# A change to a kernel

A Trainium2 kernel in raw Bass. Each change is traced through the code before it is run; then its result is given, and at the end why.

## The inputs

From the reference program:

~~~python
D_MODEL = 1024
BATCH = 1
SEQ = 256
DEPTH = 1
CHUNK = 64
DN_HEADS = 4
DN_DK = 128
DN_DV = 128
CONV_K = 4
SB_HEADS = 8
SB_DH = 64
SB_BLOCK = 128
N_EXPERTS = 16
N_GROUPS = 4
EXPERTS_PER_GROUP = N_EXPERTS // N_GROUPS
TOP_K = 2
D_FF_EXPERT = 512
LN_EPS = 1e-5
RMS_EPS = 1e-6
DEEPNORM_ALPHA = (2 * DEPTH) ** 0.25
DEEPNORM_BETA = (8 * DEPTH) ** -0.25
DN_WIDTH = DN_HEADS * DN_DK
DN_VWIDTH = DN_HEADS * DN_DV
SB_WIDTH = SB_HEADS * SB_DH
IN_WIDTHS = (DN_WIDTH, DN_WIDTH, DN_VWIDTH, DN_VWIDTH, DN_HEADS, DN_HEADS,
             SB_WIDTH, SB_WIDTH, SB_WIDTH, D_MODEL, D_MODEL)
D_IN = sum(IN_WIDTHS)
kernel_name = 'hybrid_deltanet_stickbreaking_grouped_moe'
_drawn_inputs = setup_inputs
def setup_inputs(seed: int = 0) -> dict:
    key = jax.random.key(seed)
    ks = jax.random.split(key, 20)
    f32 = jnp.float32
    def nrm(k, shape, scale):
        return jax.random.normal(k, shape, f32) * scale
    conv_ch = 2 * DN_WIDTH + DN_VWIDTH
    dt = jnp.exp(jax.random.uniform(ks[4], (DEPTH, DN_HEADS), f32, math.log(1e-3), math.log(1e-1)))
    return {
        'x': nrm(ks[0], (BATCH, SEQ, D_MODEL), 1.0),
        'w_in': nrm(ks[1], (DEPTH, D_MODEL, D_IN), D_MODEL ** -0.5),
        'conv_w': nrm(ks[2], (DEPTH, CONV_K, conv_ch), CONV_K ** -0.5),
        'dn_a_log': jnp.log(jax.random.uniform(ks[3], (DEPTH, DN_HEADS), f32, 1.0, 16.0)),
        'dn_dt_bias': dt + jnp.log(-jnp.expm1(-dt)),
        'dn_norm_w': 1.0 + nrm(ks[5], (DEPTH, DN_DV), 0.02),
        'p_a': nrm(ks[6], (DEPTH, DN_VWIDTH, D_MODEL), DN_VWIDTH ** -0.5),
        'p_b': nrm(ks[7], (DEPTH, SB_WIDTH, D_MODEL), SB_WIDTH ** -0.5),
        'w_out': nrm(ks[8], (DEPTH, D_MODEL, D_MODEL), DEEPNORM_BETA * D_MODEL ** -0.5),
        'ln1_g': 1.0 + nrm(ks[9], (DEPTH, D_MODEL), 0.02),
        'ln1_b': nrm(ks[10], (DEPTH, D_MODEL), 0.02),
        'w_router': nrm(ks[11], (D_MODEL, N_EXPERTS), D_MODEL ** -0.5),
        'router_bias': nrm(ks[12], (N_EXPERTS,), 0.01),
        'w_gate': nrm(ks[13], (DEPTH, N_EXPERTS, D_MODEL, D_FF_EXPERT), D_MODEL ** -0.5),
        'w_up': nrm(ks[14], (DEPTH, N_EXPERTS, D_MODEL, D_FF_EXPERT), D_MODEL ** -0.5),
        'w_down': nrm(ks[15], (DEPTH, N_EXPERTS, D_FF_EXPERT, D_MODEL), DEEPNORM_BETA * D_FF_EXPERT ** -0.5),
        'ln2_g': 1.0 + nrm(ks[16], (DEPTH, D_MODEL), 0.02),
        'ln2_b': nrm(ks[17], (DEPTH, D_MODEL), 0.02),
    }
def setup_inputs(seed=0):
    import zlib
    import numpy as np
    out = dict(_drawn_inputs(seed))
    spreads = {}
    factors = {'dn_norm_w': 4.445, 'ln2_g': 2.859, 'ln2_b': 2.874}
    for name, (base, spread) in spreads.items():
        noise = np.random.default_rng([zlib.crc32(name.encode()), seed]).standard_normal(out[name].shape)
        drawn = base * np.exp(spread * noise) if base else spread * noise
        out[name] = jnp.asarray(drawn.astype(out[name].dtype))
    for name, factor in factors.items():
        out[name] = (out[name] * factor).astype(out[name].dtype)
    return out
~~~

## The kernel

This version passes the check below. Parts that the changes do not touch are left out, as marked.

~~~python
from contextlib import ExitStack
import concourse.bass as bass
from concourse import mybir
import numpy as np
F32 = mybir.dt.float32
F32R = mybir.dt.float32r
I32 = mybir.dt.int32
ALU = mybir.AluOpType
ACT = mybir.ActivationFunctionType
AX_X = mybir.AxisListType.X
P = 128
D = 1024
KD = D // P
S = 256
TT = S // P
H = 4
U = TT * H
SH, DH = 8, 64
NE, NG, EPG = 16, 4, 4
# ... lines 20 to 27 left out
HALF = 2048
NSLOT = 4
NRAW = 8
LO_CUT = 1536
# ... lines 32 to 34 left out
STICK_UNIT = 12
# ... lines 36 to 40 left out
C_IDENT, C_TRIU, C_TRIL, C_ONES, C_NEG, C_LEV1 = (P * i for i in range(6))
# ... lines 42 to 70 left out
class Steps:
    def __init__(self, eng, sem):
        self.eng, self.sem, self.n = eng, sem, 0
    def then(self, ins):
        self.n += 1
        ins.then_inc(self.sem, 1)
        self.eng.wait_ge(self.sem, self.n)
def hybrid_moe_block(nc, consts, x, w_in, conv_w, dn_a_log, dn_dt_bias, dn_norm_w, p_a, p_b, w_out,
                     ln1_g, ln1_b, w_router, router_bias, w_gate, w_up, w_down, ln2_g, ln2_b, out):
    ctx = ExitStack()
    with ctx:
        def sem(name):
            return ctx.enter_context(nc.semaphore(name))
# ... lines 84 to 92 left out
        R_RAW, R_HI, R_LO = (region(NSLOT * 4 * HALF) for _ in range(3))
        R_X, R_QKV, R_CONV, R_Z = region(16 * KB), region(12 * KB), region(2 * H * (S + 4) * 4), region(4 * KB)
        R_SQ, R_SK, R_SV, R_GATE = region(4 * KB), region(4 * KB), region(4 * KB), region(16 * KB)
        R_B = [region(4 * KB) for _ in range(6)]
# ... lines 97 to 102 left out
        whi = place("whi", [P, NSLOT, HALF], R_HI, F32R)
        wlo = place("wlo", [P, NSLOT, HALF], R_LO, F32R)
# ... lines 105 to 107 left out
        xres = place("xres", [P, TT, D], R_X)
# ... lines 109 to 111 left out
        raw = place("raw", [P, 2, H, S + 4], R_CONV)
        L = place("L", [P, U, P], R_CONV)
        DEC = place("DEC", [P, U, P], R_CONV + 4 * KB)
        VB = place("VB", [P, U, P], R_CONV)
        KDEC = place("KDEC", [P, H, P], R_CONV + 4 * KB)
# ... lines 117 to 120 left out
        T = place("T", [P, U, P], R_B[1])
# ... lines 122 to 128 left out
        QKT = place("QKT", [P, U, P], R_B[5])
# ... lines 130 to 134 left out
        QS = place("QS", [P, H, P], R_B[3])
        VN = place("VN", [P, H, P], R_B[3] + 2 * KB)
        O = place("O", [P, U, P], R_B[4])
        OSQ = place("OSQ", [P, U, P], R_STICK)
        ON = place("ON", [P, U, P], R_B[0])
# ... lines 140 to 157 left out
        SEL = place("SEL", [P, 5, TT, P], R_GATE)
# ... lines 159 to 161 left out
        wr = place("wr", [P, KD, NE], R_SV + 2048)
# ... lines 163 to 174 left out
        def c(at, n=P):
            return cst[:, at:at + n]
        ident, triu, tril, ones, neg = (c(x_) for x_ in (C_IDENT, C_TRIU, C_TRIL, C_ONES, C_NEG))
# ... lines 178 to 187 left out
        ssq, rms = cols(U), cols(U)
# ... lines 189 to 197 left out
        psum = ctx.enter_context(nc.psum_tensor("psum", [P, 8, 512], F32))
        bank = [psum[:, i, :] for i in range(8)]
        def quads(t):
            return t.rearrange("p (k s) -> p k s", s=P)
        def quad(t, j):
            return t[:, j * P:(j + 1) * P]
        x_in = [sem(f"x_in{t}") for t in range(TT)]
        (ident_in, cst_in, small_in, ln1_in, ln2_in, wr_in, late_in, xres_in) = (sem(n) for n in (
            "ident_in", "cst_in", "small_in", "ln1_in", "ln2_in", "wr_in", "late_in", "xres_in"))
        raw_in = [sem(f"raw_in{i}") for i in range(NSLOT)]
        expert_in = [sem(f"expert_in{i}") for i in range(NRAW)]
        hi_done, lo_vector, lo_pool = sem("hi_done"), sem("lo_vector"), sem("lo_pool")
# ... lines 210 to 212 left out
        proj_a, proj_sb = sem("proj_a"), sem("proj_sb")
# ... lines 214 to 219 left out
        kk_psum, lq_sb, lt_psum, lt_sb, qkt_sb = (sem(n) for n in (
            "kk_psum", "lq_sb", "lt_psum", "lt_sb", "qkt_sb"))
        lev_mask, lev_y, lev_ysb, lev_p, lev_u, lev_tt, lev_t = (sem(n) for n in (
            "lev_mask", "lev_y", "lev_ysb", "lev_p", "lev_u", "lev_tt", "lev_t"))
        vk_psum, vb_sb = sem("vk_psum"), sem("vb_sb")
# ... lines 225 to 233 left out
        mix_psum, var1, rstd1, x1_sb, x1t_psum, x1t_sb = (sem(n) for n in ("mix_psum", "var1", "rstd1", "x1_sb", "x1t_psum", "x1t_sb"))
# ... lines 235 to 237 left out
        xg_psum, xgh_sb, xgl_sb, cur_sb, cg_sb = (sem(n) for n in ("xg_psum", "xgh_sb", "xgl_sb", "cur_sb", "cg_sb"))
        silu_sb, hid_sb, ht_psum, hth_sb, htl_sb = (sem(n) for n in ("silu_sb", "hid_sb", "ht_psum", "hth_sb", "htl_sb"))
        y_psum, yh_sb, yl_sb, sc_psum, sc_done = (sem(n) for n in ("y_psum", "yh_sb", "yl_sb", "sc_psum", "sc_done"))
        var2, rstd2, out_sb, out_done = sem("var2"), sem("rstd2"), sem("out_sb"), sem("out_done")
        bn_sem = sem("bn_sem")
        dve_steps, act_steps, pool_steps = sem("dve_steps"), sem("act_steps"), sem("pool_steps")
# ... lines 244 to 249 stand in the diff
        out_d = out.rearrange("b (t p) d -> (b t) p d", p=P)
        win_d, pa_d, pb_d, wout_d = (w.rearrange("l (k p) n -> (l p) k n", p=P) for w in (w_in, p_a, p_b, w_out))
        expert_d = [w_gate.rearrange("l e (p k) f -> (l e) p (k f)", k=KD),
                    w_up.rearrange("l e (p k) f -> (l e) p (k f)", k=KD),
                    w_down.rearrange("l e (p k) d -> (l e) p (k d)", k=KF)]
        def row(ap):
            return ap.partition_broadcast(P).rearrange("p a d -> p (a d)")
        def s4(t, n):
            return t[:, n % NSLOT, :].rearrange("p (k n) -> p k n", k=4)
        def s2(t, n):
            return t[:, n % NSLOT, :].rearrange("p (k n) -> p k n", k=2)
        def wait_split(eng, n, i=None):
            for lo_part in (lo_vector, lo_pool):
                eng.wait_ge(lo_part, (n + 1) + (0 if i is None else PASS * i))
        def raw_half(n):
            return wraw[:, n % NSLOT, :] if n < PRE else expert_raw[(n - PRE) % NRAW]
# ... lines 266 to 268 left out
        def unit_bank(u):
            return u % 4 if u < STICK_UNIT else u % 2
# ... lines 271 to 273 left out
        def _(sp):
            for t in range(TT):
                sp.dma_start(x0[:, t, :], x_d[t]).then_inc(x_in[t], 16)
            for n in range(PRE):
# ... lines 278 to 285 left out
                dst = s4(wraw, n) if n < PB0 else s2(wraw, n)
                sp.dma_start(dst, src).then_inc(raw_in[n % NSLOT], 16)
                if n == WO0:
                    sp.wait_ge(halves_used, 2 * NB)
                    for t in range(TT):
                        sp.dma_start(xres[:, t, :], x_d[t]).then_inc(xres_in, 16)
            def half_load(n, group):
                j, w = PASS_ORDER[(n - PRE) // 2]
                h = (n - PRE) % 2
                sp.dma_start(raw_half(n), expert_d[w][bass.ds(group * EPG + j, 1), :, h * HALF:(h + 1) * HALF]
# ... lines 296 to 303 left out
            for n in range(PRE + 1, PRE + PASS):
                if n >= PRE + NRAW:
                    wait_split(sp, n - NRAW)
                elif n >= PRE + NSLOT:
# ... lines 308 to 316 left out
            for t, half in [(t, half) for t in range(TT) for half in range(2)]:
                sp.wait_ge(out_sb, 2 * t + half + 1)
                hs_ = slice(half * 512, (half + 1) * 512)
# ... lines 320 to 322 left out
        def _(pe):
            mm, tr = nc.tensor.matmul, nc.tensor.transpose
            def mm3(o, wh, wl, vh, vl, start, stop):
                mm(o, wh, vh, start=start, stop=False)
                mm(o, wh, vl, start=False, stop=False)
                return mm(o, wl, vh, start=False, stop=stop)
# ... lines 329 to 334 left out
            for t in range(TT):
                pe.wait_ge(x_in[t], 16)
                for half in range(2):
                    for k in range(4):
                        last = tr(quad(bank[2 * t + half], k), quad(x0[:, t, :], 4 * half + k), ident)
                    last.then_inc(xt_psum, 1)
            keep_clock(20, idle[:, 0:P], idle[:, :], bank[7])
# ... lines 342 to 363 stand in the diff
                            last = mm3(o, xh[:, k, t], xl[:, k, t], s4(whi, n)[:, k % 4, :],
                                       s4(wlo, n)[:, k % 4, :], **fl)
                        final = sub == 1 or not channel_major
                        if final and part == 1 and k % 4 == 3:
                            last.then_inc(halves_used, 1)
                        elif final and part == 0 and k == KD - 1:
                            last.then_inc(proj_a, 1)
            def level_y(n):
                pe.wait_ge(lev_mask, n)
                for half in range(2):
                    pe.wait_ge(lev_t, 2 * (n - 1) + half + 1)
                    if n == 1:
                        pe.wait_ge(vb_sb, 1)
                    for j in range(4):
                        u = 4 * half + j
                        last = mm(quad(bank[4 + 2 * half], j), CM[:, u, :], T[:, u, :], start=True, stop=True)
                    last.then_inc(lev_y, 1)
            def level_p(n):
                for half in range(2):
                    pe.wait_ge(lev_ysb, 2 * (n - 1) + half + 1)
                    pe.wait_ge(lev_u, 2 * (n - 1) + half + 1)
                    for j in range(4):
                        u = 4 * half + j
                        last = mm(quad(bank[5 + 2 * half], j), Y[:, u, :], UT[:, u, :], start=True, stop=True)
                    last.then_inc(lev_p, 1)
            def level_t(n):
                for half in range(2):
                    pe.wait_ge(lev_u, 2 * n + half + 1)
                    for j in range(4):
                        u = 4 * half + j
                        last = tr(quad(bank[4 + 2 * half], j), UT[:, u, :], ident)
                    last.then_inc(lev_tt, 1)
            def scores(g):
                if g == 0:
                    pe.wait_ge(proj_sb, STICK_UNIT)
                else:
                    pe.wait_ge(obl_sb, g)
                for e in range(2):
                    rows = slice(e * DH, (e + 1) * DH)
# ... lines 403 to 414 left out
            def values(g):
                pe.wait_ge(s_att, g + 1)
                for e in range(2):
                    h = 2 * g + e
                    att = stick[:, 2, e, :]
                    o = bank[2][e * DH:(e + 1) * DH, :]
# ... lines 421 to 434 stand in the diff
            pe.wait_ge(wbal_sb, 1)
            for k in range(KD):
                last = mm3(bank[4][0:8, 0:S], wbah[:, k, :], wbal[:, k, :], xh[:, k, :], xl[:, k, :],
                           start=(k == 0), stop=(k == KD - 1))
            last.then_inc(ba_psum, 1)
            project(2, 0)
            pe.wait_ge(ba_sb, 1)
            for t in range(TT):
                last = tr(bank[4][:, S + t * 8:S + t * 8 + 8], baT[0:8, t * P:(t + 1) * P], cst[0:8, C_IDENT:C_IDENT + 8])
            last.then_inc(ba_psum, 1)
            project(2, 1)
            project(3, 0)
            project(3, 1)
# ... lines 448 to 452 left out
            project(4, 0)
            project(4, 1)
            pe.wait_ge(g_sb, 1)
            pe.wait_ge(rn_ln, 1)
            mm(bank[4][:, 0:U], triu, gg, start=True, stop=True)
            mm(bank[4][:, U:2 * U], ones, gg, start=True, stop=True).then_inc(gc_psum, 1)
            for u in range(U):
                last = mm(quad(bank[5 + u // 4], u % 4), GB[:, u, :], triu, start=True, stop=True)
            last.then_inc(gc_psum, 1)
            project(5, 0)
            project(5, 1)
            pe.wait_ge(qk_norm, 1)
            pe.wait_ge(dif_sb, 1)
            for u in range(U):
                last = mm(quad(kkb[u // 4], u % 4), head_tile(1, u), head_tile(1, u), start=True, stop=True)
            last.then_inc(kk_psum, 1)
            for u in range(U):
                last = mm(quad(qkb[u // 4], u % 4), head_tile(0, u), head_tile(1, u), start=True, stop=True)
            last.then_inc(kk_psum, 1)
            scores(0)
            project(6, 0)
            pe.wait_ge(lq_sb, 1)
            for u in range(U):
                last = tr(quad(kkb[u // 4], u % 4), L[:, u, :], ident)
            last.then_inc(lt_psum, 1)
            pe.wait_ge(lq_sb, 2)
            for u in range(U):
                last = tr(quad(qkb[u // 4], u % 4), QKT[:, u, :], ident)
            last.then_inc(lt_psum, 1)
            project(6, 1, ks=range(4))
            key_sums(0)
            project(6, 1, ks=range(4, KD))
            pe.wait_ge(lt_sb, 1)
            pe.wait_ge(qkt_sb, 1)
            for u in range(U):
                last = tr(quad(bank[5 + 2 * (u // H)], u % H), head_tile(2, u), ident)
# ... lines 489 to 557 left out
            project(10, 1, 1)
            pe.wait_ge(s1_sb, 1)
            pe.wait_ge(lev_u, 14)
            for h in range(H):
                last = mm(quad(bank[6], h), head_tile(1, H + h), S1[:, h, :], start=True, stop=True)
            last.then_inc(ks_psum, 1)
            for h in range(H):
                last = mm(quad(bank[7], h), head_tile(0, H + h), S1[:, h, :], start=True, stop=True)
            last.then_inc(ks_psum, 1)
            pe.wait_ge(obl_sb, 4)
            pe.wait_ge(proj_sb, 2 * NB)
            branch_b(0)
            pe.wait_ge(r1_sb, 1)
            for h in range(H):
                last = mm(quad(bank[4], h), UT[:, H + h, :], R1[:, h, :], start=True, stop=True)
# ... lines 573 to 575 left out
            for h in range(H):
                last = mm(quad(bank[6], h), QKT[:, H + h, :], VN[:, h, :], start=True, stop=True)
            last.then_inc(o_psum, 1)
            branch_b(2)
            def branch_a_t(t):
                pe.wait_ge(on_sb, t + 1)
                for h in range(H):
                    last = tr(quad(bank[5 + 2 * t], h), ON[:, t * H + h, :], ident)
# ... lines 584 to 596 left out
            def mix(t, hs, half):
                for kk in range(2):
                    k = 2 * hs + kk
                    ts, cs_ = slice(t * P, (t + 1) * P), slice(half * 512, (half + 1) * 512)
                    last = mm3(bank[2 * t + half], mh[:, k, ts], ml[:, k, ts], s2(whi, WO0 + hs)[:, kk, cs_],
                               s2(wlo, WO0 + hs)[:, kk, cs_], start=(k == 0), stop=(k == KD - 1))
# ... lines 603 to 606 left out
                for half in range(2):
                    last = mix(0, hs, half)
            last.then_inc(mix_psum, 1)
            for hs in range(4):
                last = mix(1, hs, 0)
            last.then_inc(mix_psum, 1)
# ... lines 613 to 626 stand in the diff
            mix(1, 0, 1).then_inc(halves_used, 1)
            x1_transposed(0)
            for hs in range(1, 4):
                mix(1, hs, 1).then_inc(halves_used, 1)
            logits(0)
            clock = dict(weights=mh[:, 6, 0:P], moving=mh[:, 6:8, :].rearrange("p k s -> p (k s)"), b=bank[7])
# ... lines 633 to 636 left out
            for t in range(TT):
                pe.wait_ge(lgt_sb, t + 1)
                last = tr(bank[6][:, t * NE:(t + 1) * NE], lgt[0:NE, t * P:(t + 1) * P], cst[0:NE, C_IDENT:C_IDENT + NE])
# ... lines 640 to 647 left out
            def gather(i):
                for half in range(2):
                    for k in range(4):
                        for t in range(TT):
                            last = mm(quad(bank[7 - 7 * half], k), x1k(t)[:, 4 * half + k, :],
# ... lines 653 to 659 left out
            for n in range(5):
                for t in range(TT):
                    last = tr(bank[1 + n // 2][:, (n % 2) * S + t * P:(n % 2) * S + (t + 1) * P], SEL[:, n, t, :], ident)
# ... lines 663 to 670 left out
            def expert_pass(i, last_pass):
                def half_ready(n):
                    wait_split(pe, n, i)
                def gate_or_up(m):
                    j, w = PASS_ORDER[m]
                    for h in range(2):
                        n = PRE + 2 * m + h
                        half_ready(n)
                        for k in range(4):
                            kt = 4 * h + k
                            last = mm3(bank[2 * (j % 2) + w], xgh[:, kt, :], xgl[:, kt, :], s4(whi, n)[:, k, :],
# ... lines 682 to 739 left out
                for o in range(2):
                    os_ = slice(o * 512, (o + 1) * 512)
                    places = [(bank[[7, 4, 5, 6][2 * o + t]], slice(t * P, (t + 1) * P)) for t in range(TT)]
# ... lines 743 to 754 left out
        def _(act):
# ... lines 756 to 759 left out
            nc.scalar.copy(normw, raw[:, 0, 0, 0:1]).then_inc(table_in, 1)
# ... lines 761 to 766 left out
            for t in range(TT):
                for half in range(2):
                    act.wait_ge(xt_psum, 2 * t + half + 1)
                    nc.scalar.copy(xh[:, 4 * half:4 * half + 4, t * P:(t + 1) * P],
                                   quads(bank[2 * t + half])).then_inc(xh_sb, 1)
            def to_hi(n, i=None):
                if n < PRE:
                    act.wait_ge(raw_in[n % NSLOT], 16 * (n // NSLOT + 1))
                else:
                    m = n - PRE
                    turns = 0 if i is None else (PASS // NRAW * 16) * i
                    act.wait_ge(expert_in[m % NRAW], turns + 16 * (m // NRAW + 1))
                if n >= NSLOT:
                    act.wait_ge(halves_used, (n - NSLOT + 1) + (0 if i is None else PASS * i))
                nc.scalar.copy(whi[:, n % NSLOT, :], raw_half(n)).then_inc(hi_done, 1)
            def block_hi(b):
                to_hi(2 * b)
                to_hi(2 * b + 1)
            def evacuate(b, part):
# ... lines 786 to 792 stand in the diff
                    act.wait_ge(halves_used, 2 * b + 2)
                a = slice(2 * part, 2 * part + 2)
                if kind == "qkv":
                    if u == 0:
                        act.wait_ge(pads, 1)
                    if b == 2:
                        act.wait_ge(conv_done, 1)
                    ins = nc.scalar.copy(raw[:, b % 2, a, 3:3 + S], o2)
                elif kind == "sq":
                    ins = nc.scalar.mul(sqT[:, a, :], o2, DH ** -0.5)
                elif kind == "sk":
                    ins = nc.scalar.copy(skT[:, a, :], o2)
                elif kind == "sv":
                    ins = nc.scalar.copy(sv[:, part, :], o)
                elif kind == "z":
                    ins = nc.scalar.copy(zg[:, part * 512:(part + 1) * 512], o)
                else:
                    g = 4 * (b - 7) + 2 * part
                    ins = nc.scalar.copy(gates[:, g:g + 2, :], o2)
                ins.then_inc(proj_sb, 1)
            def silu_block(blk):
                act.wait_ge(conv_done, blk + 1)
                v = qkvT[:, 4 * blk:4 * blk + 4, :]
                a_(v, v, ACT.Silu).then_inc(silu_done, 1)
                if blk < 2:
                    act.wait_ge(silu_done, blk + 1)
                    if blk == 0:
# ... lines 820 to 826 stand in the diff
            nc.scalar.copy(wbah[:, :, :], wba).then_inc(wbah_sb, 1)
            evacuate(0, 0)
            evacuate(0, 1)
            block_hi(2)
            evacuate(1, 0)
            evacuate(1, 1)
            block_hi(3)
            act.wait_ge(ba_psum, 1)
            nc.scalar.copy(baT[0:8, :], bank[4][0:8, 0:S]).then_inc(ba_sb, 1)
            silu_block(0)
            act.wait_ge(ba_psum, 2)
            nc.scalar.copy(ba, bank[4][:, S:S + 16]).then_inc(ba_sb, 1)
            evacuate(2, 0)
            evacuate(2, 1)
            block_hi(4)
# ... lines 842 to 845 left out
            block_hi(5)
# ... lines 847 to 854 left out
            a_(rn[:, :].rearrange("p (b s) -> p b s", b=4), psum[:, 4:8, :], ACT.Ln,
# ... lines 856 to 860 left out
            block_hi(6)
# ... lines 862 to 865 left out
            def y_sb(n):
                for half in range(2):
                    act.wait_ge(lev_y, 2 * (n - 1) + half + 1)
                    nc.scalar.copy(Y[:, 4 * half:4 * half + 4, :], quads(bank[4 + 2 * half])).then_inc(lev_ysb, 1)
            def t_sb():
                for half in range(2):
                    act.wait_ge(lev_tt, half + 1)
                    nc.scalar.copy(T[:, 4 * half:4 * half + 4, :], quads(bank[4 + 2 * half])).then_inc(lev_t, 1)
            def scores_sb(g):
# ... lines 875 to 877 left out
                nc.scalar.copy(stick[:, 0, :, :], psum[:, 2:4, 0:384]).then_inc(z_sb, 1)
# ... lines 879 to 887 left out
            def branch_b(g):
                act.wait_ge(av_psum, g + 1)
                nc.scalar.copy(obh[:, g, :], bank[2][:, 0:S]).then_inc(obh_sb, 1)
# ... lines 891 to 899 left out
            nc.scalar.copy(LT[:, 4:8, :], quads(bank[4])).then_inc(lt_sb, 1)
            act.wait_ge(lt_psum, 2)
            nc.scalar.copy(QKT[:, :, :].rearrange("p (b j) c -> p b (j c)", b=2), psum[:, 5:7, :]).then_inc(qkt_sb, 1)
# ... lines 903 to 916 left out
            to_hi(18)
# ... lines 918 to 920 left out
            to_hi(19)
# ... lines 922 to 926 left out
            to_hi(20)
# ... lines 928 to 930 left out
            to_hi(21)
# ... lines 932 to 936 left out
            to_hi(PB0)
            evacuate(10, 0)
            to_hi(PB0 + 1)
            act.wait_ge(u0_psum, 1)
            nc.scalar.copy(U0[:, :, :], quads(bank[6])).then_inc(u0_sb, 1)
            act.wait_ge(proj_sb, 14)
            a_(zg[:, :], zg[:, :], ACT.Silu).then_inc(zg_silu, 1)
            act.wait_ge(s1_psum, 1)
            nc.scalar.copy(S1[:, :, :], quads(bank[4])).then_inc(s1_sb, 1)
# ... lines 946 to 951 left out
            for h in range(H):
                ins = nc.scalar.mul(QS[:, h, :], quad(bank[7], h), expg[:, H + h:H + h + 1])
            ins.then_inc(qs_sb, 1)
            to_hi(PA0)
            act.wait_ge(vn_psum, 1)
            nc.scalar.copy(VN[:, :, :], quads(bank[4])).then_inc(vn_sb, 1)
            act.wait_ge(proj_sb, 2 * NB)
            a_(gates[:, KD:2 * KD, :], gates[:, KD:2 * KD, :], ACT.Sigmoid).then_inc(gates_sb, 1)
            output_squares(1)
            to_hi(PA0 + 1)
            def branch_a_hi(t):
                act.wait_ge(oat_psum, t + 1)
                nc.scalar.mul(oah[:, :, t * P:(t + 1) * P], quads(bank[5 + 2 * t]), normw).then_inc(oah_sb, 1)
            branch_a_hi(0)
            branch_a_hi(1)
            a_(gates[:, 0:KD, :], gates[:, 0:KD, :], ACT.Sigmoid).then_inc(gates_sb, 1)
            act.dma_start(lnp[:, 0, :], row(ln1_g)).then_inc(ln1_in, 16)
# ... lines 969 to 975 stand in the diff
                if pair == 3:
                    to_hi(WO0 + 2)
                act.wait_ge(msum_sb, pair + 1)
                nc.scalar.copy(mh[:, 2 * pair:2 * pair + 2, :],
                               msum[:, pair % 2, :].rearrange("p (a s) -> p a s", a=2)).then_inc(mh_sb, 1)
            to_hi(WO0 + 3)
            act.wait_ge(wr_in, 16)
            for t in range(TT):
                for half in range(2):
                    act.wait_ge(x1t_psum, 2 * t + half + 1)
                    nc.scalar.copy(x1T[:, 4 * half:4 * half + 4, t * P:(t + 1) * P],
                                   quads(bank[2 * t + half])).then_inc(x1t_sb, 1)
                if t == 0:
                    for h in range(4):
                        to_hi(PRE + h)
                act.wait_ge(lgt_psum, t + 1)
                a_(lgt[0:NE, t * P:(t + 1) * P], bank[4 + t][0:NE, 0:P], ACT.Sigmoid).then_inc(lgt_sb, 1)
            act.wait_ge(x1_sb, 4)
            act.dma_start(lnp[:, 0, :], row(ln2_g)).then_inc(ln2_in, 16)
            act.dma_start(lnp[:, 1, :], row(ln2_b)).then_inc(ln2_in, 16)
            nc.scalar.mul(r2[:, :, :], xres[:, :, :], ALPHA).then_inc(r2_init, 1)
            def xg_hi(i):
                for half in range(2):
                    act.wait_ge(xg_psum, i * 2 + (half + 1))
                    nc.scalar.copy(xgh[:, 4 * half:4 * half + 4, :], quads(bank[7 - 7 * half])).then_inc(xgh_sb, 1)
            xg_hi(0)
            act.wait_ge(selt_psum, 1)
            for n in range(0, 5, 2):
                m = min(2, 5 - n)
                nc.scalar.copy(SELT[:, n:n + m, :], bank[1 + n // 2][:, 0:m * S].rearrange("p (n s) -> p n s", s=S))
            act.wait_ge(selt_psum, 2)
            nc.scalar.copy(cg, bank[6][:, 0:5 * EPG]).then_inc(selt_sb, 1)
            act.wait_ge(npass_sb, 1)
            before_last = act.value_load(small_i[0:1, 1:2], min_val=NG - 1, max_val=NPASS_MAX - 1)
            def expert_pass(i, last_pass):
                def matrix_hi(m):
                    for h in range(2):
                        to_hi(PRE + 2 * m + h, i)
# ... lines 1014 to 1019 left out
                def hid_t(j):
                    act.wait_ge(ht_psum, i * 4 + (j + 1))
                    nc.scalar.copy(hth[j % 2][:, :, :], quads(bank[4])).then_inc(hth_sb, 1)
# ... lines 1023 to 1040 left out
                if not last_pass:
                    xg_hi(i + 1)
                    to_hi(PRE + PASS, i)
                for o in range(2):
# ... lines 1045 to 1048 left out
                    nc.scalar.copy(yh[:, o * 512:(o + 1) * 512], bank[5 + o]).then_inc(yh_sb, 1)
                if not last_pass:
                    to_hi(PRE + PASS + 1, i)
# ... lines 1052 to 1056 left out
        def _(pool):
            nc.gpsimd.memset(raw[:, :, :, 0:3], 0.0).then_inc(pads, 1)
            steps = Steps(pool, pool_steps)
            def to_lo(n, i=None):
                pool.wait_ge(hi_done, (n + 1) + (0 if i is None else PASS * i))
                s = n % NSLOT
                nc.gpsimd.tensor_tensor(wlo[:, s, LO_CUT:], raw_half(n)[:, LO_CUT:], whi[:, s, LO_CUT:].bitcast(F32),
                                        ALU.subtract).then_inc(lo_pool, 1)
            def level_mask(n):
                if n > 1:
# ... lines 1067 to 1074 stand in the diff
            for n in (15, 16, 17):
                to_lo(n)
            level_mask(2)
            level_mask(3)
            to_lo(18)
            level_mask(4)
            to_lo(19)
            to_lo(20)
            level_mask(5)
            to_lo(21)
            level_mask(6)
            to_lo(PB0)
            to_lo(PB0 + 1)
            for t in range(TT):
                pool.wait_ge(rms_in, t + 1)
                hs_ = slice(t * H, (t + 1) * H)
                nc.gpsimd.tensor_tensor(rms[:, hs_], ssq[:, hs_], c(C_SMALL + 1, H), ALU.pow).then_inc(rms_done, 1)
                to_lo(PA0 + t)
            for n in range(WO0, WO0 + 4):
                to_lo(n)
            def power(t, var, ready):
                pool.wait_ge(var, t + 1)
                nc.gpsimd.tensor_tensor(rstd[:, t:t + 1], rstd[:, t:t + 1], c(C_SMALL + 1, 1), ALU.pow).then_inc(ready, 1)
            power(0, var1, rstd1)
            to_lo(PRE)
            power(1, var1, rstd1)
            for h in range(1, 4):
                to_lo(PRE + h)
# ... lines 1103 to 1105 left out
            def expert_pass(i, last_pass):
                pool.wait_ge(halves_used, PASS * i + (PRE + 1))
                nc.gpsimd.tensor_copy(selt_cur[:, :], SELT[:, bass.ds(i, 1), :].rearrange("p n s -> p (n s)")).then_inc(cur_sb, 1)
                for n in range(PRE + NSLOT, PRE + PASS + (0 if last_pass else NSLOT)):
                    to_lo(n, i)
# ... lines 1111 to 1116 left out
        def _(dve):
            v = nc.vector
            steps = Steps(dve, dve_steps)
            def to_lo(n, i=None):
                dve.wait_ge(hi_done, (n + 1) + (0 if i is None else PASS * i))
                s = n % NSLOT
                v.tensor_tensor(wlo[:, s, 0:LO_CUT], raw_half(n)[:, 0:LO_CUT], whi[:, s, 0:LO_CUT].bitcast(F32), ALU.subtract).then_inc(lo_vector, 1)
            def block_lo(b):
                to_lo(2 * b)
                to_lo(2 * b + 1)
            def u_update(n):
                for half in range(2):
                    dve.wait_ge(lev_p, 2 * (n - 1) + half + 1)
                    us = UT[:, 4 * half:4 * half + 4, :]
                    v.tensor_tensor(us, us, quads(bank[5 + 2 * half]), ALU.subtract).then_inc(lev_u, 1)
                    if n <= 4:
                        dve.wait_ge(lev_u, 2 * n + half + 1)
                        hs_ = slice(4 * half, 4 * half + 4)
                        v.transpose(T[:, hs_, :].rearrange("p u c -> p (u c)"),
                                    UT[:, hs_, :].rearrange("p u c -> p (u c)")).then_inc(lev_t, 1)
            def mask_scores(g):
                dve.wait_ge(z_sb, g + 1)
                diag = stick[:, 0, :, :].rearrange("p e (b s) -> p e b s", s=P)[:, :, 0:3:2, :]
                v.tensor_tensor(diag, diag, neg.unsqueeze(1).unsqueeze(1).to_broadcast([P, 2, 2, P]),
                                ALU.add).then_inc(z_masked, 1)
            def softplus(g):
# ... lines 1143 to 1146 left out
                steps.then(v.scalar_tensor_tensor(stick[:, 1, :, :], stick[:, 0, :, :], 0.0, stick[:, 1, :, :],
                                                  ALU.max, ALU.add))
                steps.then(v.tensor_copy(sph[:, :, :], stick[:, 1, :, :]))
                v.tensor_tensor(spl[:, :, :], stick[:, 1, :, :], sph[:, :, :].bitcast(F32), ALU.subtract).then_inc(s_sp, 1)
            def exponents(g):
                dve.wait_ge(cs_psum, g + 1)
                v.tensor_tensor(stick[:, 2, :, 0:S], stick[:, 0, :, 0:S], bank[2].rearrange("p (e s) -> p e s", e=2),
                                ALU.subtract)
                v.tensor_tensor(stick[:, 2, :, S:S + P], stick[:, 0, :, S:S + P],
                                bank[3][:, 0:2 * P].rearrange("p (e s) -> p e s", e=2), ALU.subtract).then_inc(s_t, 1)
            def branch_b(g):
                dve.wait_ge(obh_sb, g + 1)
                v.tensor_tensor(obl[:, g, :], bank[2][:, 0:S], obh[:, g, :].bitcast(F32), ALU.subtract).then_inc(obl_sb, 1)
            v.memset(idle[:, :], 0.0).then_inc(idle_set, 1)
            for t in range(TT):
                for half in range(2):
                    dve.wait_ge(xh_sb, 2 * t + half + 1)
# ... lines 1164 to 1170 stand in the diff
            v.tensor_tensor(wbal[:, :, :], wba, wbah[:, :, :].bitcast(F32), ALU.subtract).then_inc(wbal_sb, 1)
            dve.wait_ge(cw_psum, 1)
            v.tensor_copy(convw, bank[4][:, 0:CONV_K * 3 * H]).then_inc(cw_sb, 1)
            dve.wait_ge(cw_sb, 1)
            dve.wait_ge(pads, 1)
            def conv(blk):
                dve.wait_ge(proj_sb, 2 * blk + 2)
                for k in range(CONV_K):
                    for h in range(H):
                        j = 4 * blk + h
                        src, dst = raw[:, blk % 2, h, k:k + S], qkvT[:, j, :]
                        w = convw[:, k * 3 * H + j:k * 3 * H + j + 1]
                        if k == 0:
                            ins = v.tensor_scalar(dst, src, w, None, ALU.mult)
                        else:
                            ins = v.scalar_tensor_tensor(dst, src, w, dst, ALU.mult, ALU.add)
                    if k < CONV_K - 1:
                        steps.then(ins)
                ins.then_inc(conv_done, 1)
            block_lo(2)
            conv(0)
            block_lo(3)
# ... lines 1193 to 1197 left out
            steps.then(v.tensor_tensor(g3, ba3[:, :, H:2 * H], dtb.unsqueeze(1).to_broadcast([P, TT, H]), ALU.add))
            v.tensor_scalar(b3, ba3[:, :, 0:H], -1.0, None, ALU.mult).then_inc(gb_pre, 1)
            block_lo(4)
            conv(2)
            block_lo(5)
            dve.wait_ge(gb_exp, 1)
            v.tensor_scalar_add(gb2, gb2, 1.0)
            steps.then(v.scalar_tensor_tensor(gg, gg, 0.0, gb1, ALU.max, ALU.add))
            v.reciprocal(beta, gb2)
            steps.then(v.scalar_tensor_tensor(g3, g3, -1.0, nalog.unsqueeze(1).to_broadcast([P, TT, H]), ALU.mult, ALU.mult))
            v.tensor_copy(GB[:, :, :], gg.unsqueeze(2).to_broadcast([P, U, P])).then_inc(g_sb, 1)
            dve.wait_ge(rn_done, 1)
            qv, kv = (qkvT[:, 4 * i:4 * i + 4, :].rearrange("p a s -> p (a s)") for i in range(2))
            v.scalar_tensor_tensor(qv, qv, P ** -0.5, rn[:, 0:D], ALU.mult, ALU.mult)
            v.tensor_tensor(kv, kv, rn[:, D:2 * D], ALU.mult).then_inc(qk_norm, 1)
            block_lo(6)
            dve.wait_ge(gc_psum, 1)
            v.tensor_copy(gcum, bank[4][:, 0:U])
            v.tensor_copy(glast, bank[4][:, U:2 * U]).then_inc(gc_sb, 1)
            dve.wait_ge(gc_sb, 1)
            dve.wait_ge(gc_psum, 2)
            v.tensor_tensor(kdc, glast, gcum, ALU.subtract)
            for u in range(U):
                ins = v.tensor_scalar(DEC[:, u, :], quad(bank[5 + u // 4], u % 4),
                                      gcum[:, u:u + 1], 0.0, ALU.subtract, ALU.max)
            ins.then_inc(dif_sb, 1)
            dve.wait_ge(dec_exp, 1)
            dve.wait_ge(eg_done, 1)
            v.scalar_tensor_tensor(nbg, beta, -1.0, expg, ALU.mult, ALU.mult)
# ... lines 1227 to 1229 left out
            steps.then(v.tensor_tensor(DEC[:, :, :], DEC[:, :, :], tril.unsqueeze(1).to_broadcast([P, U, P]), ALU.mult))
            dve.wait_ge(kk_psum, 1)
            for u in range(U):
                ins = v.scalar_tensor_tensor(L[:, u, :], quad(kkb[u // 4], u % 4),
                                             beta[:, u:u + 1], DEC[:, u, :], ALU.mult, ALU.mult)
            ins.then_inc(lq_sb, 1)
            dve.wait_ge(kk_psum, 2)
            for t in range(TT):
                ins = v.tensor_tensor(QKT[:, 4 * t:4 * t + 4, :], quads(qkb[t]), DEC[:, 4 * t:4 * t + 4, :], ALU.mult)
            ins.then_inc(lq_sb, 1)
            mask_scores(0)
            to_lo(14)
# ... lines 1242 to 1256 stand in the diff
                v.tensor_scalar(VB[:, u, :], quad(bank[5 + 2 * (u // H)], u % H), beta[:, u:u + 1], None, ALU.mult)
            for h in range(H):
                ins = v.tensor_scalar(KDEC[:, h, :], quad(bank[4], h), kdc[:, h:h + 1], None, ALU.mult)
            ins.then_inc(vb_sb, 1)
            mask_scores(1)
            to_lo(16)
            to_lo(17)
            softplus(1)
# ... lines 1265 to 1269 left out
            to_lo(18)
# ... lines 1271 to 1273 left out
            to_lo(19)
# ... lines 1275 to 1277 left out
            to_lo(20)
# ... lines 1279 to 1281 left out
            to_lo(21)
            branch_b(3)
            to_lo(PB0)
            u_update(6)
            to_lo(PB0 + 1)
            def output_norm(t):
                hs_ = slice(t * H, (t + 1) * H)
                dve.wait_ge(osq_sb, t + 1)
                steps.then(v.tensor_reduce(ssq[:, hs_], OSQ[:, hs_, :], AX_X, ALU.add))
                v.tensor_scalar(ssq[:, hs_], ssq[:, hs_], 1.0 / P, RMS_EPS, ALU.mult, ALU.add).then_inc(rms_in, 1)
            def norm_gate(t):
# ... lines 1293 to 1295 left out
                for u in range(t * H, (t + 1) * H):
                    ins = v.scalar_tensor_tensor(ON[:, u, :], O[:, u, :], rms[:, u:u + 1],
                                                 zg[:, u * P:(u + 1) * P], ALU.mult, ALU.mult)
                ins.then_inc(on_sb, 1)
# ... lines 1300 to 1304 left out
            for h in range(H):
                ins = v.scalar_tensor_tensor(R1[:, h, :], quad(bank[6], h), nbg[:, H + h:H + h + 1],
                                             VB[:, H + h, :], ALU.mult, ALU.add)
            ins.then_inc(r1_sb, 1)
            norm_gate(0)
            to_lo(PA0)
            dve.wait_ge(o_psum, 2)
            dve.wait_ge(qs_sb, 1)
            v.tensor_tensor(O[:, H:U, :], QS[:, :, :], quads(bank[6]), ALU.add).then_inc(o_sb, 1)
            output_norm(1)
            def branch_a_lo(t):
                dve.wait_ge(oah_sb, t + 1)
                ts = slice(t * P, (t + 1) * P)
                v.scalar_tensor_tensor(oal[:, :, ts], quads(bank[5 + 2 * t]), normw, oah[:, :, ts].bitcast(F32),
                                       ALU.mult, ALU.subtract).then_inc(oal_sb, 1)
# ... lines 1320 to 1327 left out
            for pair in range(4):
# ... lines 1329 to 1332 left out
                ins = v.tensor_tensor(gp[4 + pair], gp[4 + pair], bank2(pair), ALU.mult)
# ... lines 1334 to 1339 left out
            def merge(pair):
# ... lines 1341 to 1345 left out
                v.tensor_tensor(merged(pair), gp[pair], gp[4 + pair], ALU.add).then_inc(msum_sb, 1)
            def merged_lo(pair):
                dve.wait_ge(mh_sb, pair + 1)
                ps = slice(2 * pair, 2 * pair + 2)
                v.tensor_tensor(ml[:, ps, :], merged(pair), mh[:, ps, :].bitcast(F32), ALU.subtract).then_inc(ml_sb, 1)
# ... lines 1351 to 1360 left out
            def norm_stats(t, count, done):
                dve.wait_ge(bn_sem, count)
                steps.then(v.bn_aggr(mv[:, 2 * t:2 * t + 2], st[:, t, :, :].rearrange("p h s -> p (h s)")))
                v.tensor_scalar_add(rstd[:, t:t + 1], mv[:, 2 * t + 1:2 * t + 2], LN_EPS).then_inc(done, 1)
            def normalise(dst, t, ready, done):
                steps.then(v.scalar_tensor_tensor(dst, dst, mv[:, 2 * t:2 * t + 1], lnp[:, 0, :], ALU.subtract, ALU.mult))
                dve.wait_ge(ready, t + 1)
                for half in range(2):
                    hs_ = slice(half * 512, (half + 1) * 512)
                    v.scalar_tensor_tensor(dst[:, hs_], dst[:, hs_], rstd[:, t:t + 1], lnp[:, 1, hs_],
                                           ALU.mult, ALU.add).then_inc(done, 1)
# ... lines 1372 to 1412 left out
            v.sem_inc(gsel_sb, 1)
# ... lines 1414 to 1423 left out
            def selection(n):
                for t in range(TT):
                    ins = v.tensor_scalar(SEL[:, n, t, :], iota, rank5[:, t * 5 + n:t * 5 + n + 1],
# ... lines 1427 to 1438 left out
            for t in range(TT):
                ins = v.tensor_scalar(comb[:, t * NE:(t + 1) * NE], comb[:, t * NE:(t + 1) * NE],
                                      wsum[:, t:t + 1], None, ALU.mult)
            steps.then(ins)
            for t in range(TT):
                v.tensor_copy(c5[:, t, 0:NG, :], comb[:, t * NE:(t + 1) * NE].rearrange("p (g j) -> p g j", j=EPG))
                ins = v.tensor_reduce(c5[:, t, NG, :], comb[:, t * NE:(t + 1) * NE].rearrange("p (g j) -> p j g", j=EPG),
                                      AX_X, ALU.add)
            ins.then_inc(sel_sb, 1)
            def xg_lo(i):
                for half in range(2):
                    dve.wait_ge(xgh_sb, i * 2 + (half + 1))
                    ks = slice(4 * half, 4 * half + 4)
                    v.tensor_tensor(xgl[:, ks, :], quads(bank[7 - 7 * half]), xgh[:, ks, :].bitcast(F32),
                                    ALU.subtract).then_inc(xgl_sb, 1)
# ... lines 1454 to 1467 left out
            def expert_pass(i, last_pass):
# ... lines 1469 to 1471 left out
                def hidden(j):
# ... lines 1473 to 1477 left out
                    v.scalar_tensor_tensor(hid[:, :], silu_g[:, :], cgcur[:, j:j + 1],
                                           bank[2 * (j % 2) + 1], ALU.mult, ALU.mult).then_inc(hid_sb, 1)
                def hid_t(j):
                    dve.wait_ge(hth_sb, i * 4 + (j + 1))
                    v.tensor_tensor(htl[j % 2][:, :, :], quads(bank[4]), hth[j % 2][:, :, :].bitcast(F32),
                                    ALU.subtract).then_inc(htl_sb, 1)
# ... lines 1484 to 1507 left out
                for o in range(2):
                    dve.wait_ge(yh_sb, i * 2 + (o + 1))
                    os_ = slice(o * 512, (o + 1) * 512)
                    v.tensor_tensor(yl[:, os_], bank[5 + o], yh[:, os_].bitcast(F32), ALU.subtract).then_inc(yl_sb, 1)
# ... lines 1512 to 1514 left out
                for o in range(2):
                    for t in range(TT):
# ... lines 1517 to 1519 left out
                        v.tensor_tensor(rs, rs, bank[[7, 4, 5, 6][m]], ALU.add).then_inc(sc_done, 1)
# ... lines 1521 to 1550 left out
~~~

## The check

Each version is built for the chip and then run in the instruction-level simulator with its race detector on. The run must end, and the outputs must be finite and agree with the reference within bounds. A version can fail by a data race, a semaphore race, a deadlock, NaN or inf, wrong values, a read of memory that it has not written, or a refusal by the build. The simulator fills memory that was never written with NaN and refuses most reads of bytes that still belong to an earlier tile.

## Change 1, to the kernel above

~~~diff
--- before.py
+++ after.py
@@ -244,6 +244,7 @@
         wbah_sb, wbal_sb, lgt_psum, lgt_sb = sem("wbah_sb"), sem("wbal_sb"), sem("lgt_psum"), sem("lgt_sb")
         table_in = sem("table_in")
         rn_ln = sem("rn_ln")
+        hi_first, lo_first = sem("hi_first"), sem("lo_first")
         idle_set = sem("idle_set")
         zg_silu, gates_sb = sem("zg_silu"), sem("gates_sb")
         x_d = x.rearrange("b (t p) d -> (b t) p d", p=P)
@@ -342,22 +343,27 @@
             pe.wait_ge(xl_sb, 4)
             def project(b, part, only=None, ks=range(KD)):
                 u = 2 * b + part
-                o = bank[unit_bank(u)]
                 channel_major = BLOCKS[b][1] not in ("sv", "z")
                 if only != 1:
-                    if u < STICK_UNIT and u >= 4:
+                    if u in (2, 3):
+                        pe.wait_ge(proj_sb, u - 1)
+                    elif u < STICK_UNIT and u >= 4:
                         pe.wait_ge(proj_sb, u - 3)
                     elif u >= STICK_UNIT:
                         pe.wait_ge(proj_sb, u - 1)
                 for sub in range(2 if channel_major else 1) if only is None else (only,):
                     a = (2 * part + sub) * P
+                    o, at_ = (bank[2 * sub + part], 0) if b == 0 else (bank[unit_bank(u)], sub * S)
                     for k in ks:
                         n = 2 * b + k // 4
-                        if k % 4 == 0 and part == 0 and sub == 0:
-                            wait_split(pe, n)
+                        if part == 0 and sub == 0:
+                            if k == 0 and b == 0:
+                                pe.wait_ge(lo_first, 1)
+                            elif k % 4 == 0 or (k == 2 and b == 0):
+                                wait_split(pe, n)
                         fl = dict(start=(k == 0), stop=(k == KD - 1))
                         if channel_major:
-                            last = mm3(o[:, sub * S:(sub + 1) * S], s4(whi, n)[:, k % 4, a:a + P],
+                            last = mm3(o[:, at_:at_ + S], s4(whi, n)[:, k % 4, a:a + P],
                                        s4(wlo, n)[:, k % 4, a:a + P], xh[:, k, :], xl[:, k, :], **fl)
                         else:
                             t = slice(part * P, (part + 1) * P)
@@ -421,14 +427,17 @@
                     mm(o[:, 0:S], sv[:, 0, h * DH:(h + 1) * DH], att[:, 0:S], start=True, stop=False)
                     last = mm(o[:, P:S], sv[:, 1, h * DH:(h + 1) * DH], att[:, S:S + P], start=False, stop=True)
                 last.then_inc(av_psum, 1)
-            for ks in (range(4), range(4, KD)):
+            for ks in (range(2), range(2, 4)):
                 for part in range(2):
-                    project(0, part, 0, ks)
-            project(0, 0, 1)
+                    for sub in range(2):
+                        project(0, part, sub, ks)
+            project(0, 0, 0, range(4, KD))
+            project(0, 0, 1, range(4, KD))
             pe.wait_ge(small_in, 16 * 5)
             nrow = CONV_K * 3 * H
             tr(bank[4][:, 0:nrow], cwrow[0:nrow, :], cst[0:nrow, C_IDENT:C_IDENT + nrow]).then_inc(cw_psum, 1)
-            project(0, 1, 1)
+            project(0, 1, 0, range(4, KD))
+            project(0, 1, 1, range(4, KD))
             project(1, 0)
             project(1, 1)
             pe.wait_ge(cw_sb, 1)
@@ -613,14 +622,15 @@
             def x1k(t):
                 return xres[:, t, :].rearrange("s (p k) -> s k p", k=KD)
             def x1_transposed(t):
-                pe.wait_ge(x1_sb, 2 * t + 2)
-                for half in range(2):
+                for half in range(2):
+                    pe.wait_ge(x1_sb, 2 * t + half + 1)
                     for k in range(4):
-                        last = tr(quad(bank[2 * t + half], k), x1k(t)[:, 4 * half + k, :], ident)
+                        last = tr(quad(bank[2 * t + half], k), quad(xres[:, t, :], 4 * half + k), ident)
                     last.then_inc(x1t_psum, 1)
             def logits(t):
-                pe.wait_ge(x1t_sb, 2 * t + 2)
                 for k in range(KD):
+                    if k % 4 == 0:
+                        pe.wait_ge(x1t_sb, 2 * t + k // 4 + 1)
                     last = mm(bank[4 + t][0:NE, 0:P], wr[:, k, :], x1T[:, k, t * P:(t + 1) * P],
                               start=(k == 0), stop=(k == KD - 1))
                 last.then_inc(lgt_psum, 1)
@@ -786,7 +796,7 @@
                 kind = BLOCKS[b][1]
                 u = 2 * b + part
                 o = bank[unit_bank(u)]
-                o2 = o.rearrange("p (a s) -> p a s", a=2)
+                o2 = psum[:, part:part + 3:2, 0:S] if b == 0 else o.rearrange("p (a s) -> p a s", a=2)
                 if part == 0:
                     act.wait_ge(proj_a, b + 1)
                 else:
@@ -820,7 +830,10 @@
                         act.wait_ge(cw_psum, 1)
                     dst = sqq[:, blk * D:(blk + 1) * D].rearrange("p (a s) -> p a s", a=4)
                     a_(dst, v, ACT.Square).then_inc(sq_done, 1)
-            block_hi(0)
+            act.wait_ge(raw_in[0], 16)
+            for part, done in ((slice(0, HALF // 2), hi_first), (slice(HALF // 2, HALF), hi_done)):
+                nc.scalar.copy(whi[:, 0, part], raw_half(0)[:, part]).then_inc(done, 1)
+            to_hi(1)
             block_hi(1)
             act.dma_start(cst[:, P:], consts[:, P:NCONST]).then_inc(cst_in, 16)
             act.wait_ge(small_in, 16 * 5)
@@ -969,7 +982,7 @@
             act.dma_start(lnp[:, 1, :], row(ln1_b)).then_inc(ln1_in, 16)
             act.dma_start(rbias, router_bias.partition_broadcast(P)).then_inc(late_in, 16)
             act.dma_start(late[:, :], consts[:, NCONST:NTABLE]).then_inc(late_in, 16)
-            act.dma_start(wr[:, :, :], w_router.rearrange("(p k) e -> p k e", k=KD)).then_inc(wr_in, 16)
+            act.dma_start(wr[:, :, :], w_router.rearrange("(k p) e -> p k e", p=P)).then_inc(wr_in, 16)
             to_hi(WO0)
             to_hi(WO0 + 1)
             for pair in range(4):
@@ -1067,8 +1080,14 @@
                     pool.wait_ge(lev_y, 2 * (n - 1))
                 m = c(C_LEV + n * P).unsqueeze(1).to_broadcast([P, U, P])
                 nc.gpsimd.tensor_tensor(CM[:, :, :], LT[:, :, :], m, ALU.mult).then_inc(lev_mask, 1)
-            for n in range(15):
+            for n in range(14):
                 to_lo(n)
+            pool.wait_ge(lq_sb, 1)
+            steps.then(nc.gpsimd.tensor_tensor(T[:, :, :], L[:, :, :], c(C_LEV1).unsqueeze(1).to_broadcast([P, U, P]),
+                                               ALU.mult))
+            nc.gpsimd.tensor_tensor(T[:, :, :], T[:, :, :], ident.unsqueeze(1).to_broadcast([P, U, P]),
+                                    ALU.add).then_inc(lev_t, 2)
+            to_lo(14)
             pool.wait_ge(cst_in, 16)
             pool.wait_ge(lt_sb, 1)
             level_mask(1)
@@ -1164,7 +1183,12 @@
                     ks, ts = slice(4 * half, 4 * half + 4), slice(t * P, (t + 1) * P)
                     v.tensor_tensor(xl[:, ks, ts], quads(bank[2 * t + half]), xh[:, ks, ts].bitcast(F32),
                                     ALU.subtract).then_inc(xl_sb, 1)
-            block_lo(0)
+            for part, ready, done in ((slice(0, HALF // 2), hi_first, lo_first),
+                                      (slice(HALF // 2, LO_CUT), hi_done, lo_vector)):
+                dve.wait_ge(ready, 1)
+                v.tensor_tensor(wlo[:, 0, part], raw_half(0)[:, part], whi[:, 0, part].bitcast(F32),
+                                ALU.subtract).then_inc(done, 1)
+            to_lo(1)
             block_lo(1)
             dve.wait_ge(small_in, 16 * 5)
             dve.wait_ge(wbah_sb, 1)
@@ -1242,15 +1266,11 @@
             softplus(0)
             to_lo(15)
             ident_b = ident.unsqueeze(1).to_broadcast([P, U, P])
-            dve.wait_ge(lq_sb, 1)
-            steps.then(v.tensor_tensor(T[:, :, :], L[:, :, :], c(C_LEV1).unsqueeze(1).to_broadcast([P, U, P]), ALU.mult))
-            v.tensor_tensor(T[:, :, :], T[:, :, :], ident_b, ALU.add)
             exponents(0)
             dve.wait_ge(lt_sb, 1)
             steps.then(v.tensor_tensor(UT[:, :, :], LT[:, :, :], c(C_LEV).unsqueeze(1).to_broadcast([P, U, P]), ALU.mult))
             steps.then(v.tensor_tensor(UT[:, :, :], UT[:, :, :], ident_b, ALU.add))
             v.sem_inc(lev_u, 2)
-            v.sem_inc(lev_t, 2)
             branch_b(0)
             dve.wait_ge(vk_psum, 1)
             for u in range(U):
~~~

### Trace

1. Hunks in order.
- Semaphores: `hi_first`, `lo_first` added.
- `project`: block 0 moves to `bank[2*sub+part]`, columns 0:S. Units 2 and 3 gain a wait on `proj_sb`. Block 0 waits `lo_first` at k=0 and `wait_split` at k=2.
- PE start: block 0 runs k 0-1, then 2-3 for all four groups, then 4-7. The `cw_psum` transpose (bank 4) sits between the parts.
- `x1_transposed` / `logits`: contiguous 128-column quads of `xres`, with waits per half.
- `evacuate`: block 0 reads `psum[:, part:part+3:2, 0:S]`.
- ScalarE: half 0 of `whi` is copied in two parts.
- `wr` DMA: `(k p) e -> p k e`.
- Pool: builds `T` from `L`, then `then_inc(lev_t, 2)`, before `to_lo(14)`.
- VectorE: `wlo` of half 0 in two parts; the `T` build and `v.sem_inc(lev_t, 2)` are removed.

2. Banks of block 0. (part, sub) = (0,0), (1,0), (0,1), (1,1) gives banks 0, 1, 2, 3. Each bank holds one group, started at k=0, so interleaving cannot clear another group's written-bits. The x transposes previously in banks 0-3 were consumed under `pe.wait_ge(xl_sb, 4)`. The evacuation for part 0 takes slice 0:3:2 = banks 0, 2; for part 1, 1:4:2 = banks 1, 3. The shape is [P,2,256], matching `raw[:, 0, a, 3:3+S]`.

3. Does a signal fire before its groups end? `proj_a` fires with sub=1, part=0, k=7, in `project(0, 0, 1, range(4, KD))`; bank 0 ended one call earlier. `halves_used` reaches 1 at part 1, sub 1, k=3, the last use of half 0, and 2 at part 1, sub 1, k=7, the last use of half 1. The skill says matmuls complete in program order, so these counts cover the earlier calls.

4. Bank reuse. Unit 2 writes bank 2 after `proj_sb` >= 1 (banks 0, 2 read), and unit 3 writes bank 3 after >= 2. Unit 4 takes bank 0 at >= 1, unit 5 bank 1 at >= 2. Does the new wait stall in a cycle? ScalarE reaches `evacuate(0, 0)` after `block_hi(1)`, for slots 2 and 3 with no `halves_used` wait, then `small_in` and `wbah`. None needs project(1). Closed. While ScalarE reads banks 0 and 2, the PE writes bank 4, then 1 and 3, so there is no collision.

5. Split of half 0. `s4` gives k a width of 512, so k=0,1 are columns 0:1024. ScalarE writes these with `hi_first`; VectorE waits for it, writes `wlo` 0:1024 and raises `lo_first`; the PE waits `lo_first`. Columns 1024:2048 raise `hi_done` to 1. VectorE then covers 1024:1536 (`lo_vector`=1) and Pool 1536:2048 (`lo_pool`=1). The k=2 wait needs both. It is met in `project(0, 0, 0, range(2,4))`, ahead of the other groups' k=2. At k=4, n=1 waits for 2 and 2. `to_hi(1)` makes `hi_done` 2, so later counts are unchanged.

6. Slot reuse: `to_hi(4)` waits `halves_used` >= 1, after all PE reads of slot 0. `lo_vector`=1 comes from the second VectorE op. The skill calls VectorE's queue strict FIFO, so the first half's raw read is also done. VectorE waited on `hi_first`, which carries ScalarE's first read.

7. Router. `quad(xres[:, t, :], 4*half+k)` puts feature 128*(4*half+k)+p on partition p. `wr[p, k]` is now row 128k+p, so the contraction matches. `gather` still uses `x1k`, with no `x1T`. `normalise` increments `x1_sb` after columns 0:512 and then 512:1024, and quads 0-3 and 4-7 match those halves: t=0 waits 1, 2; t=1 waits 3, 4.

8. Could the earlier transpose overwrite mix sums still needed? The first increment follows statistics and a full-width pass on `xres`, so both banks of t were consumed. In `logits`, k=0 waits 2t+1 and k=4 waits 2t+2, and the x1T halves are disjoint. `wr_in` is waited by ScalarE before the first `x1t_sb`, which orders the weights.

9. Pool's operands. `L` is complete at `lq_sb` 1, on the last of eight VectorE ops. Is `c(C_LEV1)` loaded, given that Pool's `cst_in` wait comes later? VectorE multiplies by `tril`, from the same `cst[:, P:]` load, before `lq_sb` 1. A direct wait there is not printed, but PE's `triu` matmul also feeds `gc_psum`, which VectorE waits for. That one DMA covers C_LEV1. All operands are SBUF fp32 and the broadcast form is `level_mask`'s. Between the two Pool ops `steps.then` waits, which also meets the skill's warning on Q7 cores.

10. `lev_t`. `level_y(1)` waits 1 and 2. The later increments of VectorE and, through `lev_tt`, of ScalarE need `lev_p`, which follows `level_y(1)`, so only Pool can meet these waits. The skill states that compute semaphores increment by 1, whereas this instruction carries 2; the removed line also added 2, but as `v.sem_inc`. Whether an instruction may carry 2 is not settled by printed lines, so a small risk of refusal remains. VectorE's transposes into `T` come after `level_y(1)` through `lev_p`, so the WAR is closed.

11. Cycle? Pool stops for `lq_sb` 1 with halves 0-13 done. `lq_sb` needs `kk_psum` 1, before project(6), and project(6) uses n=12, 13. No cycle.

12. `L` and `VB` both sit at `R_CONV`. VectorE formerly read `L` itself; now Pool does. What orders VectorE's `VB` write after that read? VectorE waits `lt_sb`, `obh_sb` >= 1 in `branch_b(0)`, and `vk_psum`. Pool finishes the `L` read before `to_lo(14)`, so a PE wait for half 14 in project(7,0) ahead of `values(0)` gives Pool → `lo_pool` 15 → PE → `av_psum` → ScalarE → `obh_sb` → VectorE. The place of `values(0)` relative to project(7,0) lies in lines 489 to 557, left out. `values(0)` must await scores through `exponents(0)` and `s_att`, so a projection is the natural filler, but this is not shown. No printed line shows a race, and none fully excludes one.

13. `T` in `R_B[1]`: earlier tenants are left out. Pool starts after `lq_sb` 1, which follows `rn_done`, `gc_psum` 2, `dec_exp`, `eg_done` and `kk_psum` 1. These cover the normalisation and decay stages. `ident_b` is still defined for `UT`.

14. Weighing: the projection, split and router edits close by counts. The riskiest access is Pool's read of `L` against `VB`, closed only if `branch_b(0)`'s `dve.wait_ge(obh_sb, g + 1)` follows project(7,0). Second is the increment of 2. Neither is a demonstrated fault, so the forecast is a pass, with a data race as the main alternative.

Verdict before the run: it passes the check (chance of passing: 66 in 100).

### Result

The version failed with a data race.

~~~text
RaceCondition: Single-core race (core 0)
WRITE(VB_66) without proper synchronization with prior op READ(L_64) which is Pool instruction #21, but this WRITE is only synchronized with Pool instructions through #20.
Prior Instruction I-4180 :  PL TensorTensor wait:S[lq_sb]>=1 out=[dt.float32@T_72_set:[[1024, 128], [1, 1024]]] in=[dt.float32@L_64_set:[[1024, 128], [1, 1024]], dt.float32@cst_125_set+640:[[1680, 128], [0, 8], [1, 128]]] op=AluOpType.mult  update:S[pool_steps]++1
Current Instruction I-4649 : DVE TensorScalarPtr wait:S[vk_psum]>=1 out=[dt.float32@VB_66_set:[[1024, 128], [1, 128]]] in=[dt.float32@psum_set+2560:[[4096, 128], [1, 128]], dt.float32@small_126_set+104:[[592, 128], [1, 1]]] op0=AluOpType.mult reverse0=False op1=AluOpType.bypass reverse1=False apply_transpose=False is_tensor_scalar_addr=False is_scalar_tensor_tensor=False is_tensor_tensor_scan=False negate_second_output=False 
~~~

## Trying a fix

Step 12 found this. `WRITE(VB_66)`, VectorE I-4649, is unordered against `READ(L_64)`, Pool #21, I-4180; coverage ends at #20. A repair can tie VectorE to that read. Pool's `lev_t` increment follows it through `steps.then`, so VectorE can wait for `lev_t` 2.

~~~diff
--- before.py
+++ after.py
@@ -1273,4 +1273,5 @@
             v.sem_inc(lev_u, 2)
             branch_b(0)
+            dve.wait_ge(lev_t, 2)
             dve.wait_ge(vk_psum, 1)
             for u in range(U):
~~~

At this wait only Pool can have raised `lev_t`, by 2, so it covers both Pool ops. Later increments follow `lev_p`, which needs `level_y(1)` and thus `vb_sb`; they come after the wait. Pool needs only `lq_sb` 1 and halves up to 13, so no cycle appears. The increment of 2 evidently built. Remaining risk is a later fault that this race hid, such as an overlap in left-out tiles. Chance of passing: 86 in 100.

The patched version passed the check.

The run confirms that the `lev_t` wait cures the race, and that Pool's increment of 2 passes build and simulation; the patched version was not run on a chip. The whole change stays. The wait also covers Pool's second op, which does not read `L`, so the `VB` write gives up its overlap with that op. The printed code shows no other place that needs the same mending.

## Why change 1 failed

Bytes may be overwritten only once their last reader on another engine is known to be done. The Trainium skill's architecture page says engines synchronize only through semaphores, and unsynchronized access is a real hazard, so a chip lacks this ordering too; whether a given run would lose the race is not known. Before the change VectorE did the read itself, and `steps.then` made it wait for that op.

The trace in hindsight. Step 12 asked the right question, but then supposed a path: "a PE wait for half 14 in project(7,0) ahead of `values(0)`". That order was assumed, from the idea that a projection is "the natural filler". The message refutes it: half 14's Pool signal comes after the read and had not reached VectorE.

The printed code gave the warning: no printed wait of VectorE before the `VB` write takes a semaphore that Pool raises after its read. `lev_t`, the direct signal, is waited in the printed code only in `level_y`, and `level_y(1)` waits `vb_sb`, which comes after the `VB` write.

Step 14 named the place as riskiest yet forecast a pass.

To carry over. When a read moves to another engine, look for a wait, on the engine that next overwrites those bytes through any aliased name, for a semaphore that is raised by the moved read itself or by a later compute instruction of its engine; a path through other engines counts only if every signal and wait along it is shown, not assumed.
